# A change to a kernel

A Trainium2 kernel in raw Bass. Each change is traced through the code before it is run; then its result is given, and at the end why.

## The inputs

From the reference program:

~~~python
D_MODEL = 1024
BATCH = 1
SEQ = 256
DEPTH = 2
DEC_BATCH = 8
DEC_SEQ = 1
PAST_LEN = 256
PAGE_SIZE = 128
F32 = jnp.float32
EPS = 1e-6
POOL_WIDTH = D_MODEL // 4
POOL_GROUPS = 4
POOL_GROUP_WIDTH = POOL_WIDTH // POOL_GROUPS
POOL_WINDOWS = (2, 4, 8, 16)
POOL_PREV = max(POOL_WINDOWS) - 1
DIFF_HEADS = 4
DIFF_HEAD_DIM = D_MODEL // 16
DIFF_V_DIM = 2 * DIFF_HEAD_DIM
QK_WIDTH = DIFF_HEADS * 2 * DIFF_HEAD_DIM
ATTN_WIDTH = DIFF_HEADS * DIFF_V_DIM
Q_BLOCK = 128
SSM_WIDTH = D_MODEL // 4
SSM_GROUP_CH = 16
SSM_GROUPS = SSM_WIDTH // SSM_GROUP_CH
SSM_STATE = 64
DT_MIN = 0.001
DT_MAX = 0.1
IN_WIDTH = POOL_WIDTH + 2 * QK_WIDTH + ATTN_WIDTH + SSM_WIDTH
MIX_WIDTH = POOL_WIDTH + ATTN_WIDTH + SSM_WIDTH
NUM_BUCKETS = 32
MAX_EXACT = NUM_BUCKETS // 2
MAX_DISTANCE = 128
N_EXPERTS = 64
TOP_K = 8
N_EXPERT_GROUPS = 8
TOPK_GROUPS = 4
D_EXPERT = D_MODEL // 4
D_SHARED = D_EXPERT
ROUTED_SCALE = 2.5
kernel_name = 'hybrid_pool_diffattn_s5_moe_step'
~~~

The reference program's inputs, by name, type and shape:

~~~text
x_prompt: float32 [1, 256, 1024]
x_sample: float32 [8, 1, 1024]
cache_k: float32 [21, 2, 128, 4, 128]
cache_v: float32 [21, 2, 128, 4, 128]
state_pool: float32 [8, 2, 15, 256]
state_ssm_re: float32 [8, 2, 16, 64]
state_ssm_im: float32 [8, 2, 16, 64]
page_table: int32 [8, 2]
c_prompt: float32 [1, 1024]
c_sample: float32 [8, 1024]
rel_bias: float32 [32, 4]
w_ada: float32 [2, 1024, 6144]
b_ada: float32 [2, 6144]
norm1_g: float32 [2, 1024]
norm2_g: float32 [2, 1024]
final_g: float32 [1024]
w_in: float32 [2, 1024, 2048]
w_out: float32 [2, 1024, 1024]
pool_w: float32 [2, 4, 64, 64]
pool_scale: float32 [2, 256]
lam_q1: float32 [2, 64]
lam_k1: float32 [2, 64]
lam_q2: float32 [2, 64]
lam_k2: float32 [2, 64]
subln_g: float32 [2, 128]
ssm_a_re: float32 [2, 16, 64]
ssm_a_im: float32 [2, 16, 64]
ssm_log_dt: float32 [2, 16]
ssm_b_re: float32 [2, 16, 64, 16]
ssm_b_im: float32 [2, 16, 64, 16]
ssm_c_re: float32 [2, 16, 16, 64]
ssm_c_im: float32 [2, 16, 16, 64]
ssm_d: float32 [2, 256]
glu_w: float32 [2, 256, 256]
glu_b: float32 [2, 256]
router_w: float32 [2, 1024, 64]
router_bias: float32 [2, 64]
exp_w_gate: float32 [2, 64, 1024, 256]
exp_w_up: float32 [2, 64, 1024, 256]
exp_w_down: float32 [2, 64, 256, 1024]
shared_w_gate: float32 [2, 1024, 256]
shared_w_up: float32 [2, 1024, 256]
shared_w_down: float32 [2, 256, 1024]
~~~

## The kernel

This version passes the check below. Parts that the changes do not touch are left out, as marked.

~~~python
import math
import numpy as np
import concourse.bass as bass
from concourse import mybir
F32 = mybir.dt.float32
I32 = mybir.dt.int32
U32 = mybir.dt.uint32
ACT = mybir.ActivationFunctionType
ALU = mybir.AluOpType
AX = mybir.AxisListType
P = 128
D = 1024
KD = D // P
# ... lines 14 to 52 left out
BLOCKS = NE + SPARE
STEPS = [b for e in range(NE) for b in ([e, NE + e // 2] if e % 2 == 1 else [e])]
assert NE // 2 == SPARE and sorted(STEPS) == list(range(BLOCKS))
NSTEP = len(STEPS)
NRAW, NDOWN, NX, NY = 5, 4, 4, 4
STEP_OF_RAW = [max(range(r, NSTEP, NRAW)) for r in range(NRAW)]
assert STEP_OF_RAW[2] < STEP_OF_RAW[4] < NSTEP - 1
# ... lines 60 to 62 left out
MAIN_RAW = [[n for n in range(r, NSTEP, NRAW) if STEPS[n] < NE] for r in range(NRAW)]
MAIN_DOWN = [[n for n in range(r, NSTEP, NDOWN) if STEPS[n] < NE] for r in range(NDOWN)]
# ... lines 65 to 77 left out
K_HALF = K_T + NP_
# ... lines 79 to 94 left out
def shape_constants():
# ... lines 96 to 98 left out
    for half in range(4):
        rows = slice(64 * (half % 2), 64 * (half % 2) + 64)
        cols = slice(K_INV + NP_ * (half // 2), K_INV + NP_ * (half // 2) + NP_)
        c[rows, cols] = 1.0 / np.minimum(WINDOWS[half], t + 1)
# ... lines 103 to 135 left out
    def __init__(self, sem, per_layer, first=0):
        self.sem, self.per_layer, self.first = sem, per_layer, first
# ... lines 138 to 143 left out
        self.eng, self.sem, self.made = eng, sem, 0
# ... lines 145 to 152 left out
def program(nc, a, out):
# ... lines 154 to 161 left out
    def placed(name, of, first, shape, dt):
        return nc.alloc_sbuf_tensor_at(name, shape, dt, offset=places[of] + 4 * first)
    def sem(name):
        return keep(nc.semaphore(name))
    def sig(name, per_layer):
        return Signal(sem(name), per_layer)
# ... lines 168 to 178 left out
    oT = sb("oT", [P, HEADS, T])
# ... lines 180 to 226 left out
    ps = keep(nc.psum_tensor("ps", [P, 8, 512], F32))
# ... lines 228 to 233 left out
    half = cst[:, K_HALF:K_HALF + 2]
# ... lines 235 to 240 left out
    modrow_late = placed("modrow_late", "cosT", 0, [P, 4, 512], F32)
# ... lines 242 to 257 left out
    bb = scratch[:, 3072:3328].rearrange("p (r k c) -> p r k c", r=2, k=SC)
    crow2 = scratch[:, 3328:3840].rearrange("p (r t n) -> p r t n", r=2, t=2)
    pe64 = mixT[0:ROWS, 2:5, :].rearrange("p k t -> p (k t)")[:, 0:PAST + 1]
    comb = mixT[0:ROWS, 2:5, :].rearrange("p k t -> p (k t)")[:, 2 * T:2 * T + NS * HEADS]
    selb = oT[0:NS, :, :].rearrange("p a b -> p (a b)")[:, 0:NS * P].rearrange("p (b q) -> p b q", b=NS)
    relbs = placed("relbs", "mixT", HEADS * P, [32, NS, HEADS, 2], F32)
    relbw = mixT[0:32, :, :].rearrange("p a b -> p (a b)")[:, 0:HEADS * P].rearrange("p (h q) -> p h q", h=HEADS)
    span = 2 * (PREV + NP_)
    ue, win_a, win_b = (vflat[:, 2048 + n * span:2048 + (n + 1) * span].rearrange("p (c t) -> p c t", c=2) for n in range(3))
    pooled = mixT[:, 0:2, :]
    act_sh = scratch[:, 0:2 * T].rearrange("p (f t) -> p f t", f=2)
    scT = scratch[0:NE, 2 * T:3 * T]
    PICK = 3 * T
    pick_b = scratch[:, PICK:PICK + 3 * TOPK * BLOCKS].rearrange("p (t k b) -> p t k b", t=3, k=TOPK)
    ROW = PICK + 3 * TOPK * BLOCKS
    pick_a = [scratch[:, ROW:ROW + TOPK * P].rearrange("p (k r) -> p k r", k=TOPK),
              oT[:, :, :].rearrange("p a b -> p (a b)")[:, 0:TOPK * P].rearrange("p (k r) -> p k r", k=TOPK)]
    order = placed("order", "bbT", 0, [P, 3, NE], F32)
    spare_upto = placed("spare_upto", "bbT", 3 * NE, [P, NE], F32)[:, :]
    spare_e = placed("spare_e", "bbT", 4 * NE, [P, SPARE], F32)[:, :]
    kept = scratch[:, ROW + TOPK * NE:ROW + TOPK * NE + 3 * NE].rearrange("p (t e) -> p t e", t=3)
    gate_of = scratch[:, ROW:ROW + TOPK * NE].rearrange("p (k e) -> p k e", k=TOPK)
    spare_is = scratch[:, PICK:PICK + SPARE * NE].rearrange("p (o e) -> p o e", o=SPARE)
    silu, act, actT = (scratch[:, PICK + 256 * n:PICK + 256 * n + 256].rearrange("p (n f) -> p n f", n=2) for n in range(3))
    raw_at = [("vbuf", 0), ("kbuf", 0), ("wide", 0), ("projT", 0), ("wide", 2 * SEG)]
    raw = [placed(f"raw{n}", of, first, [P, 2, SEG], F32) for n, (of, first) in enumerate(raw_at)]
# ... lines 284 to 290 stand in the diff
    idx_y = placed("idx_y", "stS", 0, [P, BLOCKS], U32)
    idx_w = placed("idx_w", "prodm", 0, [P, SPARE], U32)
    gk = placed("gk", "prodm", SPARE, [P, 3, TOPK], F32)
    gsel = placed("gsel", "qk", 0, [NS * TOPK, NS], F32)
    gflat = placed("gflat", "qk", NS, [NS * TOPK, 1], F32)
    shared_p = rowsP[:, :, :].rearrange("p a b -> p (a b)").rearrange("p (c t) -> p c t", c=KD)
    shared_s = i0t[:, 0]
    ysum = [placed("ysum0", "cosT", 0, [P, D], F32), placed("ysum1", "rowsP", D, [P, D], F32)]
    ysam = placed("ysam", "rowsP", 0, [NS * TOPK, D], F32)
    ypart_at = [("narrow", 0), ("narrow", SEG), ("vbuf", 0), ("vbuf", SEG), ("mixT", 0), ("hT", 0), ("kbuf", 0), ("sinT", 0)]
    ypart = [[placed(f"ypart{t}{g}", *ypart_at[2 * g + t], [P, 2, D], F32) for g in range(4)] for t in range(2)]
    cflat = cosT[:, :, :].rearrange("p a b -> p (a b)")
    chosen = cflat[:, 0:192].rearrange("p (t e) -> p t e", t=3)
    beyond = cflat[:, 192:384].rearrange("p (t e) -> p t e", t=3)
    spares = cflat[:, 384:448]
    spare_row = cflat[:, 448:512]
    o8, b8, p8 = (cflat[:, 512 + 24 * n:536 + 24 * n].rearrange("p (t k) -> p t k", t=3) for n in range(3))
    idx_f = cflat[:, 592:592 + BLOCKS]
    biased = cflat[:, 800:992].rearrange("p (t e) -> p t e", t=3)
    masked = cflat[:, 992:1184].rearrange("p (t e) -> p t e", t=3)
    pairs = cflat[:, 1184:1376].rearrange("p (t g e) -> p t g e", t=3, g=NG)
    pairs2 = cflat[:, 1376:1568].rearrange("p (t g e) -> p t g e", t=3, g=NG)
    g8 = cflat[:, 1568:1760].rearrange("p (t g e) -> p t g e", t=3, g=NG)
    start_loaded = sem("start_loaded")
    pages_loaded = sem("pages_loaded")
    start_ready = sem("start_ready")
# ... lines 317 to 371 left out
    chosen_ready, sh_act, rows_ready, spare_ready, sh_added, gk_ready, gsel_ready, sam_added = \
# ... lines 373 to 384 left out
    pool_sample, st_ready, y_ready, ssm_mixed, dec_scored, dec_max, comb_ready, w32_ready, o_ready, o_var, o_root = \
        sig("mixer_vector", 11).parts()
    st_turned, glu_made = sig("ssm_tensor", 2).parts()
    st_copied = sig("st_copied", 1)
    out_made = sig("out_made", KD)
    out_added = sig("out_added", KD)
    logits = sig("logits", 1)
    scores_sig = sig("scores_sig", 1)
    scores_turned = sig("scores_turned", 1)
    places_made = sig("places_made", 1)
    picks_ready = sig("picks_ready", 3)
    table_made = sig("table_made", 3)
    sgate_moved = sig("sgate_moved", 32)
    htok_made = sig("htok_made", 6)
    htok_copied = sig("htok_copied", 6)
    hrows_stored = sig("hrows_stored", 48)
    sh_made = sig("sh_made", 2)
    sh_silu = sig("sh_silu", 1)
    sh_down = sig("sh_down", KD)
    sh_copied = sig("sh_copied", KD)
    out_first_used = sig("out_first_used", 1)
    out_last_used = sig("out_last_used", 1)
    raw_loaded = [sig(f"raw_loaded{r}", 32 * len(MAIN_RAW[r])) for r in range(NRAW)]
    down_loaded = [sig(f"down_loaded{r}", 16 * len(MAIN_DOWN[r])) for r in range(NDOWN)]
    spare_raw = [sig(f"spare_raw{r}", 32 * SPARE // 2) for r in range(2)]
    spare_down = [sig(f"spare_down{r}", 16 * SPARE // 2) for r in range(2)]
# ... lines 411 to 417 stand in the diff
    act_turned = sig("act_turned", NSTEP)
    actT_ready = sig("actT_ready", NSTEP)
    down_made = sig("down_made", NSTEP)
    y_copied = sig("y_copied", NSTEP)
    y_loaded = [[sig(f"y_loaded{g}_{t}", 16) for t in range(2)] for g in range(4)]
    ysam_loaded = sig("ysam_loaded", 16)
    y_summed = sig("y_summed", 2)
    moe_turned = sig("moe_turned", KD)
    x_ready = sig("x_ready", 1)
    cache_stored = sem("cache_stored")
    stores = sem("stores")
    y_stored = sem("y_stored")
    N_STORE = 4 + 1 + 3 + NS + 2 + 2 * NS
    last = {k: sem("last_" + k) for k in ("turned", "copied")}
    vlink, alink, plink = sem("vector_link"), sem("scalar_link"), sem("pool_link")
    layer_stores = Signal(stores, 16 * N_STORE)
    def raw_at_step(layer, n):
        if STEPS[n] >= NE:
            o = STEPS[n] - NE
            return spare_raw[o % 2].sem, spare_raw[o % 2].by(layer, 32 * (o // 2 + 1))
        return raw_loaded[n % NRAW].sem, raw_loaded[n % NRAW].by(layer, 32 * (MAIN_RAW[n % NRAW].index(n) + 1))
    def down_at_step(layer, n):
        if STEPS[n] >= NE:
            o = STEPS[n] - NE
            return spare_down[o % 2].sem, spare_down[o % 2].by(layer, 16 * (o // 2 + 1))
        return down_loaded[n % NDOWN].sem, down_loaded[n % NDOWN].by(layer, 16 * (MAIN_DOWN[n % NDOWN].index(n) + 1))
    def gathered_at(layer, n):
        return x_gathered[n % NX].sem, x_gathered[n % NX].by(layer, 16 * (n // NX + 1))
# ... lines 446 to 508 left out
    def _(sp):
# ... lines 510 to 550 left out
        for layer in range(DEPTH):
# ... lines 552 to 573 left out
            def gate_up(n):
# ... lines 575 to 586 left out
                else:
                    sp.wait_ge(gu_made.sem, gu_made.by(layer, n - NRAW + 1))
# ... lines 589 to 606 left out
            for n in range(NSTEP + 2):
                if n < NSTEP and STEPS[n] < NE:
# ... lines 609 to 621 left out
            if layer + 1 < DEPTH:
                for q in range(ADA_FIRST):
                    sp.wait_ge(gu_made.sem, gu_made.by(layer, STEP_OF_RAW[EARLY_RAW[q]] + 1))
# ... lines 625 to 642 left out
    def _(pool):
# ... lines 644 to 667 left out
        for layer in range(DEPTH):
# ... lines 669 to 733 left out
            for t in range(3):
                n = P if t < 2 else NS
                pool.wait_ge(htok_copied.sem, htok_copied.by(layer, 2 * t + 2))
                load(hrows_stored.sem, hrows[P * t:P * t + n, :], htok[0:n, t, :])
            def gather(n):
                b = STEPS[n]
                pool.indirect_dma_start(xg[n % NX][:, :], None, hrows.rearrange("t (h d) -> (t h) d", h=2),
                                        bass.IndirectOffsetOnAxis(ap=idx_x[:, b:b + 1], axis=0),
                                        bounds_check=2 * T - 1, oob_is_err=False).then_inc(x_gathered[n % NX].sem, 16)
# ... lines 743 to 753 left out
            pool.wait_ge(rows_ready.sem, rows_ready.by(layer, 1))
            pool.wait_ge(hrows_stored.sem, hrows_stored.by(layer, 48))
            for n in range(NX):
                gather(n)
            pool.wait_ge(spare_ready.sem, spare_ready.by(layer, 1))
            for n in range(NSTEP):
                if n + NX < NSTEP:
                    pool.wait_ge(x_turned.sem, x_turned.by(layer, n + 1))
                    gather(n + NX)
# ... lines 763 to 770 left out
                if m < NSTEP and STEPS[m] >= NE:
                    pool.wait_ge(gu_made.sem, gu_made.by(layer, n + 1))
# ... lines 773 to 783 left out
                if n >= 1 and m < NSTEP and STEPS[m] >= NE:
                    spare_weights("exp_w_down", dn[m % NDOWN][:, :, :].rearrange("p j n -> p (j n)"), STEPS[m] - NE, spare_down)
            scatter(NSTEP - 1)
        pool.wait_ge(stores, DEPTH * layer_stores.per_layer)
    @block.tensor
    def _(pe):
        mm = nc.tensor.matmul
        def turn(dst, src, n):
            return nc.tensor.transpose(dst, src, ident[0:n, 0:n])
        def times_one(dst, src, n):
            return mm(dst, src, ident[0:n, 0:n], start=True, stop=True)
        pe.wait_ge(start_loaded, 16 * 8)
        for k in range(KD):
            if k >= 4:
                pe.wait_ge(x_part.sem, k - 3)
            for t in range(3):
                n = P if t < 2 else NS
                ins = turn(ps[:, k % 4, P * t:P * t + n], xrows[0:n, t, P * k:P * k + P], n)
            ins.then_inc(start_ready, 1)
        pe.wait_ge(start_vector, 1)
        for h in range(HEADS):
            mm(ps[:, 4 + h, 0:PAST + 1], relbw[:, h, :], cst[0:32, K_BKT:K_BKT + PAST + 1],
# ... lines 806 to 808 left out
        for k in range(KD):
            turn(ps[:, 0, NC * k:NC * k + NC], xrows[0:NC, 3, P * k:P * k + P], NC)
        turn(ps[:, 1, 0:KD], poolrow[0:KD, 0:P], KD)
        mm(ps[0:ROWS, 2, 0:PAST + 1], relbs[:, :, :, :].rearrange("p a b c -> p (a b c)"),
           cst[0:32, K_BKT:K_BKT + PAST + 1], start=True, stop=True).then_inc(start_ready, 1)
        def warm(bank, n):
            for _ in range(n):
                mm(ps[:, bank, 0:NP_], ones, cst[:, 0:NP_], start=True, stop=True, skip_group_check=True)
        def sum_square(bank, parts, layer, k, done):
            pe.wait_ge(parts.sem, parts.by(layer, k + 1))
            ins = mm(ps[:, bank, 0:T], ones, hT[:, k, :], start=k == 0, stop=k == KD - 1, skip_group_check=True)
# ... lines 820 to 824 left out
        def ada(layer, q, bank):
# ... lines 826 to 837 left out
            for n in range(KD // 4):
                for g in range(4):
                    ins = mm(ps[32 * g:32 * g + 32, bank, :], condT[:, 2 * g + n, :], seg[:, 2 * g + n],
                             start=n == 0, stop=n == KD // 4 - 1, skip_group_check=True, tile_position=(0, 32 * g))
            ins.then_inc(ada_made.sem, 1)
        def ada_turn(layer, q, bank, first):
            pe.wait_ge(ada_copied.sem, ada_copied.by(layer, q + 1))
            rows_ = modrow_at(q)
            for j in range(4):
                ins = mm(ps[:, bank, first + NC * j:first + NC * j + NC], rows_[:, P * j:P * j + P], cst[:, K_SUM:K_SUM + NC],
# ... lines 848 to 859 left out
        def turn_first(layer):
            pe.wait_ge(params_first.sem, params_first.by(layer, 16 * N_FIRST))
            turn(ps[:, 7, 0:R_ALL], prow[:, :], R_ALL).then_inc(rows_turned.sem, 1)
        def turn_mid(layer, bank):
            pe.wait_ge(params_mid.sem, params_mid.by(layer, 16 * N_MID))
            pe.wait_ge(rows_copied.sem, rows_copied.by(layer, 1))
            turn(ps[:, bank, 0:P], hrow[:, :], P).then_inc(rows_turned.sem, 1)
        def turn_late(layer):
            pe.wait_ge(params_late.sem, params_late.by(layer, 16 * N_LATE))
            pe.wait_ge(crow_ready.sem, crow_ready.by(layer, 1))
            for c in range(2):
                ins = turn(ps[:, 7, P * (1 + c):P * (1 + c) + NS * PREV], prevrow[:, P * c:P * c + P], NS * PREV)
# ... lines 872 to 876 left out
        for layer in range(DEPTH):
            def W(s, k=1):
                pe.wait_ge(s.sem, s.by(layer, k))
            warm(5, 7 if layer > 0 else 4)
            def drive(p):
                if p >= 1:
                    W(bu_used, p)
                for j in range(2):
# ... lines 885 to 887 left out
                    if j == 0:
                        for r in range(2):
                            ins = mm(ps[:, 6, NS * (2 * r + j):NS * (2 * r + j) + NS], bbT[rows_, r, c // 4, :], u[:, NP_:T],
                                     start=True, stop=True, skip_group_check=True, tile_position=(32 * (c % 4), 0))
                        ins.then_inc(bu_first.sem, 1)
                    for r in range(2):
                        mm(ps[:, 2 + j, NP_ * r:NP_ * r + NP_], bbT[rows_, r, c // 4, :], u[:, 0:NP_],
                           start=True, stop=True, skip_group_check=True, tile_position=(32 * (c % 4), 0))
                W(bu_first, p + 1)
                for r in range(2):
                    ins = mm(ps[:, 6, NS * (2 * r + j):NS * (2 * r + j) + NS], bbT[rows_, r, c // 4, :], u[:, NP_:T],
                             start=True, stop=True, skip_group_check=True, tile_position=(32 * (c % 4), 0))
                ins.then_inc(bu_made.sem, 1)
            def read_out(p):
                W(hs_ready, p + 1)
                for j in range(2):
                    c = 2 * p + j
                    cols = slice(32 * (c % 4), 32 * (c % 4) + 32)
                    for r in range(2):
                        ins = mm(ps[cols, 4 + c // 4, 0:T], cT[:, r, c // 4, cols], hs[:, r, j, :],
# ... lines 908 to 910 left out
            def mix_pool(c):
# ... lines 912 to 917 left out
                mm(ps[:, 7, 0:T], poolw[:, c, :], pooled[:, c, :], start=True, stop=True).then_inc(pool_made.sem, 1)
            def turn_rows(c0, t, bank):
                for h in range(HEADS):
                    ins = turn(ps[:, bank, P * h:P * h + P], projT[:, c0 + h, P * t:P * t + P], P)
                ins.then_inc(rows_made.sem, 1)
            def turn_samples(c0, n, bank):
                for k in range(n):
                    ins = turn(ps[0:NS, bank, P * k:P * k + P], projT[:, c0 + k, NP_:T], P)
                ins.then_inc(rows_made.sem, 1)
            for i, c in enumerate(ORDER):
# ... lines 928 to 933 left out
                for k in range(KD):
                    if i == 0:
                        W(h_ready, 1 + k)
                    ins = mm(ps[:, i % 2, 0:T], w[:, k, P * (i % 2):P * (i % 2) + P], hT[:, k, :],
# ... lines 938 to 946 left out
                if i == 1:
                    W(crow_ready)
                    for r in range(2):
                        for t in range(2):
                            ins = turn(ps[:, 6, P * (2 * r + t):P * (2 * r + t) + P], crow2[:, r, t, :], P)
                    ins.then_inc(c_turned.sem, 1)
                    W(bpad_ready)
                    for r in range(2):
                        for t in range(2):
                            ins = turn(ps[:, 7, P * (2 * r + t):P * (2 * r + t) + P],
# ... lines 957 to 999 left out
            for c in range(2):
                ins = turn(ps[0:PREV, 0, P * c:P * c + P], projT[:, c, NP_ - PREV:NP_], P)
            ins.then_inc(rows_made.sem, 1)
            W(st_ready)
            turn(ps[0:2 * SC, 6, 0:P], stF[:, :, :].rearrange("p a b -> p (a b)"), P)
            turn(ps[:, 6, P:2 * P], stS[:, :, :, :].rearrange("p a b c -> p (a b c)"), P).then_inc(st_turned.sem, 1)
            for b in range(NS):
# ... lines 1007 to 1011 left out
                mm(ps[:, 2 + b % 2, :], selb[:, b, :], rowsS[:, 0:512], start=True, stop=True)\
                    .then_inc(q_spread.sem, 1)
                if b == 1:
                    W(gelu_ready)
                    for c in range(2):
                        for k in range(2):
                            ins = mm(ps[:, 4 + c, 0:T], gluw[:, k, P * c:P * c + P], zv[:, k, :], start=k == 0, stop=k == 1)
# ... lines 1019 to 1032 left out
            mm(ps[0:ROWS, 6, PAST:PAST + 1], prodm[:, :, :, :].rearrange("p a b c -> p (a b c)"), ones[:, 0:1],
               start=True, stop=True).then_inc(dec_turned.sem, 1)
            def scores(n):
# ... lines 1036 to 1039 left out
                for m in range(2):
                    rows_ = slice(HD * m, HD * m + HD)
                    ins = mm(ps[:, 2 - 2 * i + m, 0:keys], projT[rows_, C_Q + h, P * i:P * i + P],
# ... lines 1043 to 1052 left out
            for g in range(PAGES):
                mm(ps[:, 7, 32 * g:32 * g + 32], pe64[:, P * g:P * g + P], comb[:, :], start=True, stop=True)
            mm(ps[0:NS, 7, 64:96], aps[:, :], comb[:, :], start=True, stop=True).then_inc(dec_weights.sem, 1)
            scores(2)
            def decode_values(b):
                j = b % 4
                pe.wait_ge(v_loaded[j].sem, v_loaded[j].by(layer, 32 * (b // 4 + 1)))
                for g in range(PAGES):
                    ins = mm(ps[32 * j:32 * j + 32, 5, :], w32[:, g, b, :], vpages[b][:, g, :], start=b < 4 and g == 0,
                             stop=j > 0 and b >= 4 and g == PAGES - 1, skip_group_check=True, tile_position=(0, 32 * j))
                if b == NS - 1:
                    ins = mm(ps[0:32, 5, :], wself[:, :], rowsS[:, 1024:1536], start=False, stop=True, skip_group_check=True,
# ... lines 1065 to 1067 left out
            def out_part(c, ks):
                s = c // 2
                w = (wide[:, WIDE_OUT % 2, 0] if s == 0 else narrow[:, (s - 1) % 2]).rearrange("p (k n) -> p k n", k=KD)
                for k in ks:
                    if c == 0 and k in out_order[4:]:
                        W(attn_mixed, k - 1)
                    ins = mm(ps[:, OUT_BANK[c % 4], 0:T], w[:, k, P * (c % 2):P * (c % 2) + P], mixT[:, k, :],
# ... lines 1075 to 1078 left out
            def prompt_values(h):
# ... lines 1080 to 1082 left out
                mm(ps[:, 4, 0:NP_], rowsP[:, 2, P * h:P * h + P], sbuf_wT[:, h % 2, 0, :],
                   start=True, stop=False)
                mm(ps[:, 4, P:NP_], rowsP[:, 3, P * h:P * h + P], sbuf_wT[:, h % 2, 1, P:NP_],
                   start=False, stop=True).then_inc(pv_made.sem, 1)
            for n in range(2 * HEADS):
# ... lines 1088 to 1095 left out
                for t in range(i + 1):
                    ins = turn(ps[:, 6, P * t:P * t + P], sbuf_w[:, n % 2, P * t:P * t + P], P)
# ... lines 1098 to 1123 left out
                elif n == 5:
                    pe.wait_ge(dec_o_copied.sem, dec_o_copied.by(layer, 1))
                    for k in range(HEADS):
                        ins = mm(ps[:, 5, 32 * k:32 * k + 32], od[:, P * k:P * k + P], cst[:, K_SUM:K_SUM + 32], start=True, stop=True)
# ... lines 1128 to 1133 left out
            for h in range(HEADS):
                ins = mm(ps[32 * h:32 * h + 32, 4, 0:T], ones[:, 0:32], osq[:, h, :], start=True, stop=True,
# ... lines 1136 to 1142 left out
            for h in range(HEADS):
                mm(ps[:, SPREAD_BANK[h], 0:T], ones[32 * h:32 * h + 1, :], oroot[32 * h:32 * h + 1, :], start=True, stop=True,
# ... lines 1145 to 1154 left out
            for k in range(KD):
                W(h_ready, KD + 1 + k)
                ins = mm(ps[0:NE, 5, 0:T], rw[:, k, :], hT[:, k, :], start=k == 0, stop=k == KD - 1)
# ... lines 1158 to 1160 left out
            for t in range(3):
                n = P if t < 2 else NS
                for g in range(2):
                    if 2 * t + g >= 2:
                        W(htok_copied, 2 * t + g - 1)
                    for k in range(4):
                        ins = turn(ps[0:n, (4, 7)[g], P * k:P * k + P], hT[:, 4 * g + k, P * t:P * t + n], P)
# ... lines 1168 to 1175 left out
            for f in range(4):
                w = wide[:, 1, f // 2].rearrange("p (k n) -> p k n", k=KD)
                for k in range(KD):
                    ins = mm(ps[:, f, 0:T], w[:, k, P * (f % 2):P * (f % 2) + P], hT[:, k, :], start=k == 0, stop=k == KD - 1)
                if f in (1, 3):
                    ins.then_inc(sh_made.sem, 1)
                if f == 0:
                    W(chosen_ready)
                    before = cst[:, K_BEFORE:K_BEFORE + P]
                    for t in range(4):
                        dst = ps[:, 6, NE * t:NE * t + NE]
                        for u in range(min(t, 2) + 1):
                            ins = mm(dst, before if u == t else ones, chosen[:, u, :], start=u == 0, stop=u == t, skip_group_check=True)
                        if t == 3:
                            ins = mm(dst, ones[0:NS, :], chosen[0:NS, 2, :], start=False, stop=True, skip_group_check=True)
                    ins.then_inc(places_made.sem, 1)
            for t in range(3):
                n = P if t < 2 else NS
                W(picks_ready, t + 1)
                for k in range(TOPK):
                    ins = mm(ps[:, 6, 256:256 + BLOCKS], pick_a[t % 2][0:n, k, :], pick_b[0:n, t, k, :],
                             start=t + k == 0, stop=(t, k) == (2, TOPK - 1), skip_group_check=True)
                ins.then_inc(table_made.sem, 1)
            W(sh_act)
            pe.wait_ge(*narrow_at(layer, NARROW_SHARED))
            w = narrow[:, 1].rearrange("p (k n) -> p k n", k=2)
            W(htok_copied, 6)
            for c in range(KD):
                if c >= 3:
                    W(sh_copied, c - 2)
# ... lines 1206 to 1225 stand in the diff
                W(actT_ready, n + 1)
                pe.wait_ge(*down_at_step(layer, n))
                if n >= 2:
                    W(y_copied, n - 1)
                else:
                    W(sh_copied, KD)
                for j in range(2):
                    for h in range(2):
                        ins = mm(ps[64 * h:64 * h + 64, 5 + n % 2, :], actT[:, n % 2, 64 * j:64 * j + 64],
                                 dn[n % NDOWN][:, j, 512 * h:512 * h + 512], start=j == 0, stop=j == 1,
                                 skip_group_check=True, tile_position=(0, 64 * h))
                ins.then_inc(down_made.sem, 1)
# ... lines 1238 to 1252 stand in the diff
                if n == PREP_STEP + 3 and layer + 1 < DEPTH:
                    turn_mid(layer + 1, 7)
                if n == PREP_STEP + 6 and layer + 1 < DEPTH:
                    turn_late(layer + 1)
            down(NSTEP - 1)
            if layer + 1 < DEPTH:
                ada_early(layer + 1)
                pe.wait_ge(mod_ready.sem, mod_ready.by(layer + 1, 1))
            W(ysam_loaded, 16)
            W(gsel_ready)
            for c in range(KD):
                ins = mm(ps[:, c, NP_:T], ysam[:, P * c:P * c + P], gsel[:, :], start=True, stop=True, skip_group_check=True)
            ins.then_inc(sam_made.sem, 1)
            W(sam_added)
            W(y_loaded[3][0], 16)
            warm(7, 6)
            W(y_summed, 1)
            for c in range(KD):
                turn(ps[:, c, 0:P], ysum[0][:, P * c:P * c + P], P)
            W(y_summed, 2)
            for c in range(KD):
                turn(ps[:, c, P:2 * P], ysum[1][:, P * c:P * c + P], P).then_inc(moe_turned.sem, 1)
                if c >= 3:
                    sum_square(0, squares_1, layer + 1, c - 3, sumsq.sem)
            for k in range(KD - 3, KD):
                sum_square(0, squares_1, layer + 1, k, sumsq.sem)
        pe.wait_ge(h_ready.sem, h_ready.by(DEPTH, KD))
        for t in range(3):
            n = P if t < 2 else NS
            for g in range(2):
                for k in range(4):
                    ins = turn(ps[0:n, 1 + 2 * t + g, P * k:P * k + P], hT[:, 4 * g + k, P * t:P * t + n], P)
            ins.then_inc(last["turned"], 1)
    @block.scalar
    def _(se):
        act_ = nc.scalar.activation
# ... lines 1289 to 1293 left out
        for h in range(HEADS):
            se.wait_ge(start_ready, KD + h + 1)
            act_(skews[:, h, 0:PAST + 1], ps[:, 4 + h, 0:PAST + 1], ACT.Copy).then_inc(start_copied_a, 1)
# ... lines 1297 to 1301 left out
        def ada_copy(layer, q, bank):
# ... lines 1303 to 1307 left out
            act_(modrow_at(q), ps[:, bank, :], ACT.Copy).then_inc(ada_copied.sem, 1)
# ... lines 1309 to 1350 left out
        for layer in range(DEPTH):
            def W(s, k=1):
                se.wait_ge(s.sem, s.by(layer, k))
            def ada_columns(q, bank, first):
                W(ada_turned, q + 1)
                act_(modT[:, 4 * q:4 * q + 4, :], ps[:, bank, first:first + 4 * NC].rearrange("p (a b) -> p a b", b=NC),
                     ACT.Copy).then_inc(ada_late.sem, 1)
# ... lines 1358 to 1365 left out
            def copy_rows(n):
                W(rows_made, n + 1)
                act_(rows_to[n][0], rows_to[n][1], ACT.Copy).then_inc(rows_out.sem, 1)
            for i, c in enumerate(ORDER):
                W(proj_made, i + 1)
                act_(projT[:, c, :], ps[:, i % 2, 0:T], ACT.Copy).then_inc(proj_copied.sem, 1)
# ... lines 1372 to 1380 left out
                if i == 1:
                    W(b_turned)
                    act_(bbT[:, :, :, :].rearrange("p a b c -> p (a b c)"), ps[:, 7, :], ACT.Copy).then_inc(cb_copied.sem, 1)
# ... lines 1384 to 1387 left out
                elif i in (9, 10):
                    n = i - 9
                    W(pool_made, n + 1)
                    act_(mixT[:, n, :], ps[:, 7, 0:T], ACT.Copy, scale=pT[:, R_PS + n:R_PS + n + 1]).then_inc(pool_mixed.sem, 1)
# ... lines 1392 to 1400 left out
            act_(strow[0:2 * SC, 0, :], ps[0:2 * SC, 6, 0:P], ACT.Copy)
            act_(strow[:, 1, :], ps[:, 6, P:2 * P], ACT.Copy).then_inc(st_copied.sem, 1)
# ... lines 1403 to 1425 left out
            def turned(n):
# ... lines 1427 to 1430 left out
                act_(sbuf_wT[:, h % 2, 0:i + 1, P * i:P * i + P],
                     ps[:, 6, 0:P * (i + 1)].rearrange("p (t q) -> p t q", t=i + 1), ACT.Copy)\
# ... lines 1433 to 1435 left out
            def copy_values(h):
                W(pv_made, h + 1)
                act_(oT[:, h, 0:NP_], ps[:, 4, 0:NP_], ACT.Copy).then_inc(pv_copied.sem, 1)
            def square_values(h):
# ... lines 1440 to 1442 left out
                act_(osq[:, h, 0:NP_], oT[:, h, 0:NP_], ACT.Square)
            for n in range(2 * HEADS):
# ... lines 1445 to 1447 left out
                turned(n)
                if n + 2 < 2 * HEADS:
                    exps(n + 2)
                if n % 2 == 0 and h >= 1:
                    square_values(h - 1)
                if n == 1:
                    ada_copy(layer, WIDE_ADA - 2, 7)
                elif n == 2:
                    ada_copy(layer, WIDE_ADA - 1, 7)
                elif n == 4:
                    W(ada_turned, WIDE_ADA)
                    ada_columns(WIDE_ADA - 2, 7, 0)
                    ada_columns(WIDE_ADA - 1, 7, 64)
                    W(dec_pv, NS)
                    act_(od, ps[:, 5, :], ACT.Copy).then_inc(dec_o_copied.sem, 1)
            copy_values(HEADS - 1)
            square_values(HEADS - 1)
            W(o_ready)
            act_(osq[:, :, NP_:T], oT[:, :, NP_:T], ACT.Square).then_inc(o_squared.sem, 1)
            W(o_var)
            act_(oroot, oroot, ACT.Sqrt).then_inc(o_sd.sem, 1)
            W(pool_prompt)
            for k in range(KD):
                W(out_added, k + 1)
                act_(hT[:, k, :], xT[:, k, :], ACT.Square).then_inc(squares_2.sem, 1)
            W(ssm_mixed)
# ... lines 1474 to 1494 stand in the diff
            for c in range(KD):
                W(sh_down, c + 1)
# ... lines 1497 to 1511 stand in the diff
                    prepare_more(layer + 1)
                    prepare_sin(layer + 1)
                elif layer + 1 < DEPTH and n == PREP_STEP + 9:
                    prepare_lam(layer + 1)
            if layer + 1 < DEPTH:
                for q in range(ADA_FIRST):
                    ada_copy(layer + 1, q, q % 2)
            square(x_part, squares_1, layer + 1)
        se.wait_ge(var_ready.sem, var_ready.by(DEPTH, 1))
        act_(rstd[:, :], rstd[:, :], ACT.Sqrt).then_inc(sd_ready.sem, 1)
        yrows = projT[:, :, :].rearrange("p a b -> p (a b)")[:, 0:3 * D].rearrange("p (a b) -> p a b", a=3)
        for t in range(3):
            n = P if t < 2 else NS
            se.wait_ge(last["turned"], t + 1)
            for g in range(2):
                act_(yrows[0:n, t, 512 * g:512 * g + 512], ps[0:n, 1 + 2 * t + g, :], ACT.Copy).then_inc(last["copied"], 1)
    @block.vector
    def _(dve):
        v = nc.vector
        ts, tt, stt, cp = v.tensor_scalar, v.tensor_tensor, v.scalar_tensor_tensor, v.tensor_copy
        chain = Links(dve, vlink)
        v.memset(sm[:, 0:1], math.pi / 2)
        dve.wait_ge(start_loaded, 16 * 8)
        cp(relbw[:, :, :], relb[:, :].unsqueeze(2).to_broadcast([32, HEADS, P]))
        for m in range(2):
# ... lines 1537 to 1549 left out
        def norm_root(wait_sum, bank, var_done, wait_sd):
            wait_sum()
            ts(rstd[:, :], ps[:, bank, 0:T], 1.0 / D, EPS, ALU.mult, ALU.add).then_inc(var_done, 1)
# ... lines 1553 to 1566 left out
        def scale_of_norm(n, c, r):
            chain(ts(scA[:, n], modT[:, c:c + 8, :], 1.0, None, ALU.add))
# ... lines 1569 to 1587 left out
        def prepare_angle(layer):
# ... lines 1589 to 1593 left out
            chain(ts(S(6), S(3), 1.0 / (2 * math.pi), ROUND, ALU.mult, ALU.add))
            chain(ts(S(6), S(6), ROUND, None, ALU.subtract))
            chain(stt(S(4), S(6), -TWO_PI_A, S(3), ALU.mult, ALU.add))
            chain(stt(S(4), S(6), -TWO_PI_B, S(4), ALU.mult, ALU.add))
            ts(S(4), S(4), -3.1415925, 3.1415925, ALU.max, ALU.min).then_inc(angle_ready.sem, 1)
            dve.wait_ge(angle_ready.sem, angle_ready.by(layer, 1))
            ts(S(5), S(4), 1.0 / (2 * math.pi), None, ALU.mult)
            chain(ts(S(12), S(4), ROUND / 1024, ROUND / 1024, ALU.add, ALU.subtract))
            chain(tt(S(13), S(4), S(12), ALU.subtract))
        def prepare_bc(layer):
# ... lines 1604 to 1610 left out
            chain(ts(S(16), S(9), 1.0, None, ALU.subtract))
# ... lines 1612 to 1627 left out
            for r in range(2):
                for h in range(2):
                    ins = ts(bpad[:, r, :, h, :], bb[:, r], half[:, h:h + 1], None, ALU.mult)
# ... lines 1631 to 1651 left out
        def angles(layer, p):
# ... lines 1653 to 1655 left out
            for j in range(2):
                c = 2 * p + j
                ts(a0[:, j, :], tcol, sp_[:, 12, c:c + 1], None, ALU.mult)
                ins = ts(a1[:, j, :], tcol, sp_[:, 5, c:c + 1], ROUND, ALU.mult, ALU.add)
            chain(ins)
            chain(ts(a1, a1, ROUND, None, ALU.subtract))
# ... lines 1662 to 1667 left out
            ts(a0, a0, -3.1415925, 3.1415925, ALU.max, ALU.min).then_inc(angle_ready.sem, 1)
# ... lines 1669 to 1676 left out
        for layer in range(DEPTH):
            def W(s, k=1):
                dve.wait_ge(s.sem, s.by(layer, k))
# ... lines 1680 to 1690 left out
            for r in range(2):
                for h in range(2):
                    src = ps[:, 6, 256 * r:256 * r + 256].rearrange("p (t k h c) -> p t k h c", t=2, k=4, h=2)[:, :, :, h, :]
                    dst = cT[:, r].rearrange("p t (k h c) -> p t k h c", k=4, h=2)[:, :, :, h, :]
                    for t in range(2):
                        ins = ts(dst[:, t], src[:, t], half[:, h:h + 1], -1.0 if r else 1.0, ALU.mult, ALU.mult)
# ... lines 1697 to 1731 left out
            def pool_samples():
# ... lines 1733 to 1740 left out
                for n, w in enumerate(WINDOWS):
                    rows_, c = slice(64 * (n % 2), 64 * (n % 2) + 64), n // 2
                    ins = ts(pooled[rows_, c, NP_:T], pooled[rows_, c, NP_:T], 1.0 / w, None, ALU.mult)
# ... lines 1744 to 1774 left out
            def weights(n):
# ... lines 1776 to 1782 left out
                chain(ts(sbuf_w0[:, 0:keys], p_[:, 1, 0:keys], rs[:, 1:2], neglam, ALU.mult, ALU.mult))
# ... lines 1784 to 1788 left out
            for m in range(2):
                ts(prodm[:, :, :, m], qk[:, :, :], half[:, m:m + 1], None, ALU.mult)
# ... lines 1791 to 1808 left out
            ts(sm[0:ROWS, 9:10], sm[0:ROWS, 8:9], -1.0, None, ALU.mult).then_inc(dec_max.sem, 1)
# ... lines 1810 to 1813 left out
            ts(aps[:, :], cst[0:ROWS, K_AB:K_AB + NS], pe64[:, PAST:PAST + 1], None, ALU.mult)
            ts(comb[:, :], cst[0:ROWS, K_CMB:K_CMB + 32], sm[0:ROWS, 8:9], sm[0:ROWS, 11:12], ALU.mult, ALU.mult)\
# ... lines 1816 to 1823 left out
            for n in range(2 * HEADS):
# ... lines 1825 to 1827 left out
                if n == 6:
                    W(dec_o_turned)
                    for h in range(HEADS):
                        ins = cp(oT[:, h, NP_:T], ps[:, 5, 32 * h:32 * h + 32].rearrange("p (b h) -> p h b", h=HEADS)[:, h, :])
# ... lines 1832 to 1838 left out
            ts(oroot, ps[:, 4, 0:T], 1.0 / VD, EPS, ALU.mult, ALU.add).then_inc(o_var.sem, 1)
# ... lines 1840 to 1843 left out
            for h in range(HEADS):
                W(o_spread, h + 1)
                stt(mixT[:, 2 + h, :], ps[:, SPREAD_BANK[h], 0:T], sm[:, 7:8], oT[:, h, :], ALU.mult, ALU.mult)\
# ... lines 1847 to 1893 left out
            chain(ts(rank[:, :, :], rank[:, :, :], float(TOPG), NEG, ALU.is_ge, ALU.mult))
# ... lines 1895 to 1902 left out
            ts(chosen[:, 0:2, :], masked[:, 0:2, :], 2 * NEG, None, ALU.is_le)
            ts(chosen[0:NS, 2, :], masked[0:NS, 2, :], 2 * NEG, None, ALU.is_le).then_inc(chosen_ready.sem, 1)
# ... lines 1905 to 1910 left out
            chain(ts(spares, counts, float(B + 1), None, ALU.is_ge))
            for j in range(2, -(-T // B)):
                chain(stt(spares, counts, float(j * B + 1), spares, ALU.is_ge, ALU.add))
            chain(v.tensor_tensor_scan(spare_upto, ones[:, 0:NE], spares, 0.0, ALU.mult, ALU.add))
            chain(tt(spares, spare_upto, spares, ALU.subtract))
            chain(stt(spare_row, spares, float(B), cst[:, K_SPARE:K_SPARE + NE], ALU.mult, ALU.add))
            tt(order[:, :, :], cst[:, K_FIRST:K_FIRST + NE].unsqueeze(1).to_broadcast([P, 3, NE]), place, ALU.subtract)
            chain(stt(beyond[:, :, :], place, float(B), spare_row.unsqueeze(1).to_broadcast([P, 3, NE]), ALU.is_ge, ALU.mult))
            chain(tt(order[:, :, :], order[:, :, :], beyond[:, :, :], ALU.subtract))
            chain(tt(order[:, :, :], order[:, :, :], chosen[:, :, :], ALU.mult))
            for t in range(3):
                ins = v.max(t8[:, t, :], order[:, t, :])
            chain(ins)
            chain(ts(o8, t8[:, :, :], -1.0, float(TOP), ALU.mult, ALU.add))
            chain(ts(b8, o8, 1.0 / B, -(B - 1) / (2 * B), ALU.mult, ALU.add))
            chain(ts(b8, b8, ROUND, ROUND, ALU.add, ALU.subtract))
            chain(stt(p8, b8, -float(B), o8, ALU.mult, ALU.add))
            iota = cst[:, K_T:K_T + P]
            dst8 = cst[:, K_DST:K_DST + 3 * TOPK].rearrange("p (t k) -> p t k", t=3)
            for t in range(3):
                n = P if t < 2 else NS
                if t == 2:
                    W(table_made, 1)
                for h in range(2):
                    tt(pick_a[t % 2][0:n, :, B * h:B * h + B], iota[0:n, 0:B].unsqueeze(1).to_broadcast([n, TOPK, B]),
                       p8[0:n, t, :].unsqueeze(2).to_broadcast([n, TOPK, B]), ALU.is_equal)
                chain(tt(pick_b[0:n, t], iota[0:n, 0:BLOCKS].unsqueeze(1).to_broadcast([n, TOPK, BLOCKS]),
                         b8[0:n, t, :].unsqueeze(2).to_broadcast([n, TOPK, BLOCKS]), ALU.is_equal))
                tt(pick_b[0:n, t], pick_b[0:n, t], dst8[0:n, t, :].unsqueeze(2).to_broadcast([n, TOPK, BLOCKS]), ALU.mult)\
                    .then_inc(picks_ready.sem, 1)
            W(sh_silu)
            W(sh_made, 2)
            tt(act_sh[:, :, :], act_sh[:, :, :], ps[:, 2:4, 0:T], ALU.mult).then_inc(sh_act.sem, 1)
            W(table_made, 3)
# ... lines 1945 to 1957 stand in the diff
                    chain(ts(kept, order[:, :, :], 0.0, None, ALU.is_gt))
                    chain(tt(scr[:, :, :], scr[:, :, :], kept, ALU.mult))
                    chain(v.tensor_reduce(gsum[:, :], scr[:, :, :], AX.X, ALU.add))
                    chain(ts(gsum[:, :], gsum[:, :], 1e-30, None, ALU.max))
                    chain(v.reciprocal(gsum[:, :], gsum[:, :]))
                    for u in range(3):
                        ins = ts(scr[:, u, :], scr[:, u, :], gsum[:, u:u + 1], SCALE_R, ALU.mult, ALU.mult)
                    chain(ins)
                chain(tt(gate_of, order[:, t, :].unsqueeze(1).to_broadcast([P, TOPK, NE]),
                         t8[:, t, :].unsqueeze(2).to_broadcast([P, TOPK, NE]), ALU.is_equal))
                chain(tt(gate_of, gate_of, scr[:, t, :].unsqueeze(1).to_broadcast([P, TOPK, NE]), ALU.mult))
                ins = v.tensor_reduce(gk[:, t, :], gate_of, AX.X, ALU.add)
                if t == 2:
# ... lines 1971 to 1988 stand in the diff
                    prepare_angle(layer + 1)
                elif layer + 1 < DEPTH and n == PREP_STEP + 5:
                    prepare_mid(layer + 1)
                elif layer + 1 < DEPTH and n == PREP_STEP + 7:
                    prepare_bc(layer + 1)
                elif layer + 1 < DEPTH and n == PREP_STEP + 8:
                    prepare_late(layer + 1)
                elif layer + 1 < DEPTH and n == PREP_STEP + 10:
                    prepare_lam(layer + 1)
            copy_y(NSTEP - 1)
            W(sgate_moved, 32)
            ts(gsel[:, :], cst[0:NS * TOPK, K_AB:K_AB + NS], gflat[:, :], None, ALU.mult).then_inc(gsel_ready.sem, 1)
            for g in range(TOPK // 2):
                for t in range(2):
                    W(y_loaded[g][t], 16)
                    for k in (2 * g, 2 * g + 1):
                        part, gate = ypart[t][g][:, k % 2, :], gk[:, t, k:k + 1]
                        if k == 0:
                            link = ts(ysum[t][:, :], part, gate, None, ALU.mult)
                        else:
                            chain.wait(links[t])
                            link = stt(ysum[t][:, :], part, gate, ysum[t][:, :], ALU.mult, ALU.add)
                        if k < TOPK - 1:
                            links[t] = chain.mark(link)
                        else:
                            link.then_inc(y_summed.sem, 1)
# ... lines 2015 to 2044 left out
    arrays, ins = {}, {}
# ... lines 2046 to 2048 left out
        ins[name] = nc.dram_tensor(f"in_{name}", x.shape, mybir.dt.from_np(x.dtype), kind="ExternalInput").ap()
# ... lines 2050 to 2053 left out
~~~

## The check

Each version is built for the chip and then run in the instruction-level simulator with its race detector on. The run must end, and the outputs must be finite and agree with the reference within bounds. A version can fail by a data race, a semaphore race, a deadlock, NaN or inf, wrong values, a read of memory that it has not written, or a refusal by the build. The simulator fills memory that was never written with NaN and refuses most reads of bytes that still belong to an earlier tile.

## Change 1, to the kernel above

~~~diff
--- before.py
+++ after.py
@@ -284,7 +284,7 @@
     down_at = [("narrow", 0), ("mixT", 0), ("narrow", SEG), ("hT", 0)]
     dn = [placed(f"dn{n}", of, first, [P, 2, D], F32) for n, (of, first) in enumerate(down_at)]
     xg = [placed(f"xg{n}", "cosT", 512 * n, [P, 512], F32) for n in range(NX)]
-    xTs = [placed(f"xTs{n}", "oT", 512 * n, [P, 4, P], F32) for n in range(2)]
+    xTs = [placed(f"xTs{n}", "oT", 512 * n, [P, 2, KD, 32], F32) for n in range(2)]
     ytok = [placed(f"ytok{n}", "rowsP", 512 * n, [P, 512], F32) for n in range(NY)]
     htok = placed("htok", "projT", 0, [P, 3, D], F32)
     idx_x = placed("idx_x", "decS", 0, [P, BLOCKS], U32)
@@ -411,7 +411,6 @@
     x_gathered = [sig(f"x_gathered{r}", 16 * NSTEP // NX) for r in range(NX)]
     y_scattered = [sig(f"y_scattered{r}", 16 * NSTEP // NY) for r in range(NY)]
     x_turned = sig("x_turned", NSTEP)
-    x_copied = sig("x_copied", NSTEP)
     gu_made = sig("gu_made", NSTEP)
     silu_ready = sig("silu_ready", NSTEP)
     act_ready = sig("act_ready", NSTEP)
@@ -1206,20 +1205,13 @@
                 for k in range(2):
                     ins = mm(ps[:, (4, 5, 7)[c % 3], 0:T], w[:, k, P * c:P * c + P], act_sh[:, k, :], start=k == 0, stop=k == 1)
                 ins.then_inc(sh_down.sem, 1)
-            def turn_x(n):
-                pe.wait_ge(*gathered_at(layer, n))
-                if n >= 2:
-                    W(x_copied, n - 1)
-                for k in range(4):
-                    ins = turn(ps[:, n % 2, P * k:P * k + P], xg[n % NX][:, P * k:P * k + P], P)
-                ins.then_inc(x_turned.sem, 1)
             def gate_up(n):
-                W(x_copied, n + 1)
+                W(x_turned, n + 1)
                 pe.wait_ge(*raw_at_step(layer, n))
                 w = raw[n % NRAW][:, :, :].rearrange("p j (k q s) -> p k s j q", k=KD, s=2)
                 for k in range(KD):
                     for h in range(2):
-                        ins = mm(ps[64 * h:64 * h + 64, 2 + n % 2, 0:256], xTs[n % 2][:, k % 4, 64 * (k // 4):64 * (k // 4) + 64],
+                        ins = mm(ps[64 * h:64 * h + 64, 2 + n % 2, 0:256], xTs[n % 2][:, :, k, :],
                                  w[:, k, h], start=k == 0, stop=k == KD - 1, skip_group_check=True, tile_position=(0, 64 * h))
                 ins.then_inc(gu_made.sem, 1)
             def down(n):
@@ -1238,15 +1230,10 @@
             def turn_act(n):
                 W(act_ready, n + 1)
                 turn(ps[:, 4, 0:P], act[:, n % 2, :], P).then_inc(act_turned.sem, 1)
-            turn_x(0)
             for n in range(NSTEP):
                 gate_up(n)
-                if n == 0:
-                    turn_x(1)
                 if n >= 1:
                     down(n - 1)
-                if n + 2 < NSTEP:
-                    turn_x(n + 2)
                 turn_act(n)
                 if n == PREP_STEP and layer + 1 < DEPTH:
                     turn_first(layer + 1)
@@ -1474,21 +1461,14 @@
             W(var_ready, 2)
             root()
             shift(layer, KD, 24)
-            def copy_x(n):
-                W(x_turned, n + 1)
-                if n == 0:
-                    W(table_made, 3)
-                elif n >= 2:
-                    W(gu_made, n - 1)
-                act_(xTs[n % 2][:, :, :].rearrange("p k r -> p (k r)"), ps[:, n % 2, :], ACT.Copy).then_inc(x_copied.sem, 1)
             W(logits)
             act_(scT, ps[0:NE, 5, 0:T], ACT.Sigmoid).then_inc(scores_sig.sem, 1)
             for t in range(3):
                 n = P if t < 2 else NS
                 for g in range(2):
                     W(htok_made, 2 * t + g + 1)
-                    act_(htok[0:n, t, :].rearrange("p (k q) -> p q k", k=KD)[:, 64 * g:64 * g + 64, :],
-                         ps[0:n, (4, 7)[g], :].rearrange("p (q k) -> p q k", k=KD), ACT.Copy).then_inc(htok_copied.sem, 1)
+                    act_(htok[0:n, t, :].rearrange("p (h e k j) -> p e h j k", h=2, e=2, k=KD)[:, g],
+                         ps[0:n, (4, 7)[g], :].rearrange("p (h j k) -> p h j k", h=2, k=KD), ACT.Copy).then_inc(htok_copied.sem, 1)
             W(sh_made, 1)
             act_(act_sh[:, :, :], ps[:, 0:2, 0:T], ACT.Silu).then_inc(sh_silu.sem, 1)
             se.wait_ge(cache_stored, layer + 2)
@@ -1497,15 +1477,10 @@
                 bank = (4, 5, 7)[c % 3]
                 act_(shared_p[:, c, :], ps[:, bank, 0:NP_], ACT.Copy, scale=modT[:, 40 + c, 0:1])
                 act_(shared_s[:, c, :], ps[:, bank, NP_:T], ACT.Copy).then_inc(sh_copied.sem, 1)
-            copy_x(0)
             W(spare_ready)
             for n in range(NSTEP):
                 W(gu_made, n + 1)
                 act_(silu[:, n % 2, :], ps[:, 2 + n % 2, 0:128], ACT.Silu).then_inc(silu_ready.sem, 1)
-                if n == 0:
-                    copy_x(1)
-                if n + 2 < NSTEP:
-                    copy_x(n + 2)
                 if layer + 1 < DEPTH and n == PREP_STEP + 2:
                     prepare_exp(layer + 1)
                 elif layer + 1 < DEPTH and n == PREP_STEP + 4:
@@ -1945,13 +1920,24 @@
             table = ps[:, 6, 256:256 + BLOCKS]
             chain(ts(idx_f, table, 1.0 / TOPK, PAD / TOPK - 0.4375, ALU.mult, ALU.add))
             chain(ts(idx_f, idx_f, ROUND, ROUND, ALU.add, ALU.subtract))
-            ts(idx_x[:, :], idx_f, 2.0, half[:, 1:2], ALU.mult, ALU.add).then_inc(rows_ready.sem, 1)
+            for q in range(4):
+                ins = ts(idx_x[32 * q:32 * q + 32, :], idx_f[32 * (q // 2):32 * (q // 2) + 32, :], 2.0, float(q % 2), ALU.mult, ALU.add)
+            ins.then_inc(rows_ready.sem, 1)
             ts(idx_y[:, :], table, 2.0, cst[:, K_Y:K_Y + 1], ALU.mult, ALU.add)
             chain(tt(spare_is, spare_upto.unsqueeze(1).to_broadcast([P, SPARE, NE]),
                      iota[:, 0:SPARE].unsqueeze(2).to_broadcast([P, SPARE, NE]), ALU.is_le))
             chain(v.tensor_reduce(spare_e, spare_is, AX.X, ALU.add))
             ts(idx_w[:, :], spare_e, float(P), cst[:, K_ROW + layer:K_ROW + layer + 1], ALU.mult, ALU.add)\
                 .then_inc(spare_ready.sem, 1)
+            def turn_x(n):
+                dve.wait_ge(*gathered_at(layer, n))
+                if n >= 2:
+                    W(gu_made, n - 1)
+                for u in range(2):
+                    for e in range(2):
+                        ins = v.transpose(xTs[n % 2][64 * e:64 * e + 64, u].rearrange("p k i -> p (k i)"),
+                                          xg[n % NX][64 * u:64 * u + 64, 256 * e:256 * e + 256])
+                ins.then_inc(x_turned.sem, 1)
             links = [None, None]
             def gates(t):
                 if t == 0:
@@ -1971,18 +1957,22 @@
                     ins.then_inc(gk_ready.sem, 1)
                 else:
                     chain(ins)
+            for t in range(3):
+                gates(t)
+            for n in range(2):
+                turn_x(n)
             for n in range(NSTEP):
                 activate(n)
                 if n >= 1:
                     copy_y(n - 1)
                 copy_actT(n)
+                if n + 2 < NSTEP:
+                    turn_x(n + 2)
                 if n == 0:
                     W(sh_copied, KD)
                     tt(xT[:, :, 0:NP_], xT[:, :, 0:NP_], shared_p, ALU.add).then_inc(sh_added.sem, 1)
                     chain(tt(shared_s, shared_s, modT[:, 40:48, 1:NC], ALU.mult))
                     tt(xT[:, :, NP_:T], xT[:, :, NP_:T], shared_s, ALU.add)
-                if 1 <= n <= 3:
-                    gates(n - 1)
                 if layer + 1 < DEPTH and n == PREP_STEP + 1:
                     prepare_first(layer + 1)
                 elif layer + 1 < DEPTH and n == PREP_STEP + 3:
~~~

### Trace

1. The hunks, in order.
 - xTs: same places in oT (0 and 512), now `[P, 2, KD, 32]`.
 - x_copied is removed.
 - PE: turn_x is removed with its writes to banks 0/1; gate_up waits on x_turned and reads `xTs[n % 2][:, :, k, :]`.
 - ScalarE: copy_x is removed with its waits on x_turned, table_made and gu_made; the htok column order changes.
 - VectorE: idx_x is built by four `ts` of 32 partitions; turn_x is now four `v.transpose` calls, incrementing x_turned; gates(0..2) move ahead of the loop; turn_x(0) and turn_x(1) precede it, and turn_x(n+2) follows copy_actT(n).

2. Sizes. xTs takes 2*8*32 = 512 floats, as before. Two end at 1024, and oT holds 4*T = 1056 with T = 264. htok: 1024 = 2*2*8*32, so j = 32. The ScalarE output has free dims h, j, k: three beside the partition, within the 4-D operand layout. The PSUM source is fp32.

3. htok layout. For group g, PSUM column 256h+8j+k is feature 512g+256h+8j+k. It lands at 512h+256g+32k+j. Both g together cover all 1024 columns once. The hrows view `"t (h d) -> (t h) d"` then gives row 2t+h, column 256e+32k+j = feature 512e+256h+8j+k of token t.

4. idx_x. pick_a is written with the same p8 comparison for both B halves (B = 64), so idx_f partitions 0–63 already name all 64 rows. q = 0: partitions 0–31 from idx_f 0–31, plus 0. q = 1: partitions 32–63 from idx_f 0–31, plus 1. q = 2: 64–95 from idx_f 32–63, plus 0. q = 3: 96–127 from 32–63, plus 1. Thus xg partition 64u+32h+i holds half h of block row 32u+i. The moves start on quadrant boundaries; the Trainium skill tracks an input's and an output's start quadrant separately for VectorE. With a single SBUF tensor input, none of these is the instruction that can hang. rows_ready comes from the last of four writes on a strict FIFO engine; the idx_f chain precedes them.

5. Does the transpose yield the right operand? The Trainium skill describes the VectorE transpose as independently transposed 32×32 blocks. Input is [64, 256], output [64, 256], both multiples of 32. Input block (h, k) of call (u, e) has rows i and columns j. Output partition is 64e+32h+j, free position (u, k, i). The value is row 32u+i, feature 512e+256h+8j+k. With p = 64e+32h+j this is 8p+k.

6. Does gate_up want feature 8p+k? In the removed htok code, feature 512g+8q+k went to 128k+64g+q. After the PE turn, chunk k held feature 8p+k on partition p. The weight view is unchanged. New stationary columns run (u, i), that is 32u+i = 0..63, the same row order. Middle trip k = 5: chunk 5 of both versions holds features 8p+5. Values agree, and output partitions 64h..64h+63 stay as they were.

7. Who clears oT before turn_x(0)? pick_a[1] lies there and PE reads it for t = 1. VectorE runs `W(table_made, 3)` before building idx_f, and turn_x comes later on that queue. The removed ScalarE wait on table_made also protected silu, which overlaps pick_b; `W(spare_ready)` remains on ScalarE and is raised by VectorE after the same wait and after the spare_is reduction.

8. xTs reuse. turn_x(2) waits gu_made 1, so gate_up(0) has finished with slot 0. turn_x(50) waits 49, gate_up(48). turn_x(95) waits 94, gate_up(93). PE waits x_turned n+1 before each read. xg reuse: Pool waits x_turned n+1 before gather(n+4); the increment is now on the fourth transpose, so slot n%4 has been read whole. x_turned totals 96 per layer, its declared NSTEP. gathered_at moves to VectorE with the same values.

9. Can the new order lock up? VectorE meets turn_x(0) first: it needs gather(0), which Pool issues after rows_ready and hrows_stored, both independent of activate. At trip n, PE needs x_turned n+1, supplied by VectorE in trip n-2. For turn_x(n+2), gu_made n+1 was already awaited through activate(n)'s input, and gather(n+2) needs x_turned n-1, already raised. Pool's printed waits look back at gate_up of steps already issued. Last: turn_x(95) stands in trip 93. No cycle appears; hidden Pool lines 763–770 and 773–783 are not decided here.

10. Did x_copied order something else? Bank 4: old gate_up(0) waited on a ScalarE copy queued behind the shared-expert copies. Now turn_act(0) writes bank 4 after act_ready 1, which follows activate(0), which uses silu(0), issued on ScalarE behind every sh_copied copy; that queue is strict FIFO. Bank 5 has `W(sh_copied, KD)` in down(0). Banks 2/3: gate_up(n) follows PE's turn_act(n-2), so act_ready n-1, so both readers of step n-2 are done. For n = 0 and 1, W(sh_act) covers VectorE's read. Banks 0/1 lose their writers; the later ada use comes long after sh_silu.

11. Moved gates. gate_of and kept occupy scratch 3096–3800, over pick_a[0], released by table_made 3. silu, act and actT occupy 792–1560, and spare_is ends at 2840: no overlap. order and t8 are made earlier on VectorE. Reading earlier cannot meet data that the later position was safe from. gk was last read by VectorE itself in the preceding layer, and sgate_moved 32 was awaited there.

12. Unwritten bytes? Padding rows skipped by the bounds check keep the xg slot's older contents; a transpose moves them only within their own row's column, so they stay out of real rows. The gathers still start after idx_f in cosT was read.

13. Weighing. Layout, slot reuse and queue order all close. The riskiest access is the write to xTs over oT and its reuse, closed by `W(table_made, 3)` and `W(gu_made, n - 1)`. What remains is the builder's acceptance of an fp32 64-partition transpose with differing start quadrants, on which the Trainium skill does not say anything adverse. The forecast is a pass.

Verdict before the run: it passes the check (chance of passing: 83 in 100).

### Result

The version was refused by the build.

~~~text
AssertionError: matmul: the stationary operand (lhsT) lowers to [[512, 128], [256, 2], [1, 32]], which must be a [K, M] pattern with exactly one free dimension (got 3 dims including the partition dim); slice or rearrange lhsT so its free dims merge (the compiler back end: "RHS AP can only have one free dimension")
  line 2041, in kernel: program(nc, ins, outs)
  line 787, in program: @block.tensor
  line 1234, in _: gate_up(n)
  line 1214, in gate_up: ins = mm(ps[64 * h:64 * h + 64, 2 + n % 2, 0:256], xTs[n % 2][:, :, k, :],
~~~

## Trying a fix

The message refuses the lhsT of gate_up for having two free dimensions. The change laid xTs out as `[P, 2, KD, 32]`, a partition row of 512 floats. `xTs[n % 2][:, :, k, :]` therefore keeps u at step KD*32 = 256 with count 2, and i at step 1 with count 32: exactly the printed `[[512, 128], [256, 2], [1, 32]]`. They would merge only if u stepped 32. The removed code sliced 64 adjacent columns. A repair has to give each matmul an lhsT with exactly one free dimension. Moving u inside k would give `v.transpose` an output with gaps between its 32-column runs, or need many small calls. Splitting each 64-column matmul by u into two of 32 columns leaves the transposes alone, and the printed ada matmuls already use 32-partition outputs at `tile_position=(0, 32 * g)`. No other printed lhsT takes this xTs slice.

~~~diff
--- before.py
+++ after.py
@@ -1212,6 +1212,8 @@
                 for k in range(KD):
                     for h in range(2):
-                        ins = mm(ps[64 * h:64 * h + 64, 2 + n % 2, 0:256], xTs[n % 2][:, :, k, :],
-                                 w[:, k, h], start=k == 0, stop=k == KD - 1, skip_group_check=True, tile_position=(0, 64 * h))
+                        for u in range(2):
+                            o = 64 * h + 32 * u
+                            ins = mm(ps[o:o + 32, 2 + n % 2, 0:256], xTs[n % 2][:, u, k, :],
+                                     w[:, k, h], start=k == 0, stop=k == KD - 1, skip_group_check=True, tile_position=(0, o))
                 ins.then_inc(gu_made.sem, 1)
             def down(n):
~~~

Each stationary operand is now 128 partitions by 32 adjacent floats. Output partition 64h+32u+i receives block row 32u+i, as intended. Each quadrant starts its own group at k = 0, and the last matmul still raises gu_made once. Totals, banks and slot reuse stay as they were. The remaining risk is what the refusal hid: the builder's view of the fp32 transpose of 64 partitions, the shifted index writes, and the moved ordering. A pass is more likely than not. Chance of passing: 77 in 100.

The patched version passed the check.

The run confirms that the build accepts 32-column stationary runs and that `v.transpose` as changed passes; the patched version was not run on a chip. The patch cures the fault for the check and adds no waits. It gives up the two 64-column matmuls per k: a step now issues 32 matmuls in `gate_up`, not 16. The `xTs` declaration, with u placed inside k, is another place to mend; it would also alter the transposes' output views.

## Why change 1 failed

The deciding rule comes from the message: a matmul's lhsT must be a `[K, M]` pattern with exactly one free dimension. The refusal falls on the matmul call in `gate_up`, so no order of events matters. Before the change the rows of one chunk stood side by side in `xTs`, and `xTs[n % 2][:, k % 4, 64 * (k // 4):64 * (k // 4) + 64]` was one run of 64 floats.

On a chip. The build refuses this version, so no program exists and nothing reaches a chip.

The trace in hindsight. Step 6 went wrong. It says "New stationary columns run (u, i), that is 32u+i = 0..63". As a logical order that is right, but it never asked where those columns stand in memory. It checked which feature each partition holds and which row each column holds, and assumed that the matmul could take the operand in that form.

Step 2 counted free dims for the ScalarE copy only and never for lhsT, although the declaration beside `[:, :, k, :]` gives the steps at once. The kernel also flattens stationary operands explicitly, as in `relbs[:, :, :, :].rearrange("p a b c -> p (a b c)")`, which hints at the rule without stating it.

Step 13 says that the layout closes, which holds for the values but not for the form of the matmul's operand. It looked for the builder's objection in the transpose. The patched version leaves the four `v.transpose` calls and their start quadrants as they were, and the build takes them.

To carry over. When a change re-lays a buffer that feeds a matmul's stationary side, write out the [step, count] pairs of the lhsT slice and check that its free dims merge into one; correct values in each column do not show that.
